# A change to a kernel

A Trainium2 kernel in raw Bass. Each change is traced through the code before it is run; then its result is given, and at the end why.

## The inputs

From the reference program:

~~~python
D_MODEL = 1024
BATCH = 1
SEQ = 512
DEPTH = 1
DEC_BATCH = 1
DEC_SEQ = 64
PAST_LEN = 256
CHUNK = 64
D_CONV = D_MODEL
CONV_A_WIDTH = 3
N_HEADS = 8
HEAD_K = 128
HEAD_V = 128
KEY_DIM = N_HEADS * HEAD_K
VAL_DIM = N_HEADS * HEAD_V
QKV_DIM = 2 * KEY_DIM + VAL_DIM
CONV_B_WIDTH = 4
D_FF = 4 * D_MODEL
N_ADA = 6
EPS = 1e-6
IN_SPLITS = (D_CONV, D_CONV, D_CONV, KEY_DIM, KEY_DIM, VAL_DIM, VAL_DIM, N_HEADS, N_HEADS, D_MODEL, D_MODEL)
D_IN = sum(IN_SPLITS)
kernel_name = 'hybrid_shortconv_gdn_stream_step'
_drawn_inputs = setup_inputs
def setup_inputs(seed: int = 0) -> dict:
    key = jax.random.key(seed)
    ks = jax.random.split(key, 32)
    nrm = lambda k, shape, s: jax.random.normal(k, shape, jnp.float32) * s
    L = DEPTH
    dt = jnp.exp(jax.random.uniform(ks[20], (L, N_HEADS), jnp.float32, np.log(1e-3), np.log(1e-1)))
    return {
        'x_prompt': nrm(ks[0], (BATCH, SEQ, D_MODEL), 1.0),
        'x_sample': nrm(ks[1], (DEC_BATCH, DEC_SEQ, D_MODEL), 1.0),
        'cache_conv_a': nrm(ks[2], (L, DEC_BATCH, CONV_A_WIDTH - 1, D_CONV), 1.0),
        'cache_conv_qkv': nrm(ks[3], (L, DEC_BATCH, CONV_B_WIDTH - 1, QKV_DIM), 1.0),
        'state_delta': nrm(ks[4], (L, DEC_BATCH, N_HEADS, HEAD_K, HEAD_V), 0.1),
        'c_prompt': nrm(ks[5], (BATCH, D_MODEL), 1.0),
        'c_sample': nrm(ks[6], (DEC_BATCH, D_MODEL), 1.0),
        'ada_w': nrm(ks[7], (L, D_MODEL, N_ADA * D_MODEL), D_MODEL ** -0.5),
        'ada_b': nrm(ks[8], (L, N_ADA * D_MODEL), 0.02),
        'norm1_g': 1.0 + nrm(ks[9], (L, D_MODEL), 0.02),
        'norm2_g': 1.0 + nrm(ks[10], (L, D_MODEL), 0.02),
        'w_in': nrm(ks[11], (L, D_MODEL, D_IN), D_MODEL ** -0.5),
        'conv_a_w': nrm(ks[12], (L, CONV_A_WIDTH, D_CONV), CONV_A_WIDTH ** -0.5),
        'conv_qkv_w': nrm(ks[13], (L, CONV_B_WIDTH, QKV_DIM), CONV_B_WIDTH ** -0.5),
        'a_log': jnp.log(jax.random.uniform(ks[14], (L, N_HEADS), jnp.float32, 1.0, 16.0)),
        'dt_bias': dt + jnp.log(-jnp.expm1(-dt)),
        'out_norm_g': 1.0 + nrm(ks[15], (L, HEAD_V), 0.02),
        'w_a_out': nrm(ks[16], (L, D_CONV, D_MODEL), D_CONV ** -0.5),
        'w_b_out': nrm(ks[17], (L, VAL_DIM, D_MODEL), VAL_DIM ** -0.5),
        'w_o': nrm(ks[18], (L, D_MODEL, D_MODEL), D_MODEL ** -0.5),
        'w_ff1': nrm(ks[19], (L, D_MODEL, D_FF), D_MODEL ** -0.5),
        'w_ff2': nrm(ks[21], (L, D_FF, D_MODEL), D_FF ** -0.5),
        'final_ada_w': nrm(ks[22], (D_MODEL, 2 * D_MODEL), D_MODEL ** -0.5),
        'final_ada_b': nrm(ks[23], (2 * D_MODEL,), 0.02),
        'final_norm_g': 1.0 + nrm(ks[24], (D_MODEL,), 0.02),
    }
def setup_inputs(seed=0):
    import zlib
    import numpy as np
    out = dict(_drawn_inputs(seed))
    spreads = {}
    factors = {'norm2_g': 4.569,
     'out_norm_g': 22.59,
     'final_norm_g': 28.458,
     'final_ada_b': 3.03,
     'cache_conv_a': 5.16}
    for name, (base, spread) in spreads.items():
        noise = np.random.default_rng([zlib.crc32(name.encode()), seed]).standard_normal(out[name].shape)
        drawn = base * np.exp(spread * noise) if base else spread * noise
        out[name] = __import__('jax').numpy.asarray(drawn.astype(out[name].dtype))
    for name, factor in factors.items():
        out[name] = (out[name] * factor).astype(out[name].dtype)
    return out
~~~

## The kernel

This version passes the check below. Parts that the changes do not touch are left out, as marked.

~~~python
import concourse.bass as bass
from concourse import mybir
from concourse.bass import ds
F32 = mybir.dt.float32
F32R = mybir.dt.float32r
ALU = mybir.AluOpType
ACT = mybir.ActivationFunctionType
P = 128
D = 1024
KT = D // P
TP, TS = 512, 64
T = TP + TS
HALF = T // 2
CH = 64
NCH = T // CH
H = 8
HP = H // 2
WA, WB = 3, 4
LEVELS = 6
NEXP = 5
EPS = 1e-6
NQKV = 24
DFF = 4096
C_PB, C_PC, C_PH, C_QKV, C_Z, C_AB, C_GA, C_GB = 0, 1024, 2048, 3072, 6144, 7168, 7184, 8208
N_QKV, N_MIX, N_TAIL, N_WA, N_WB, N_WO, N_FF = 0, 24, 56, 72, 80, 88, 96
# ... lines 26 to 39 left out
    def link(self, ins):
        ins.then_inc(self.sem, 1)
        self.n += 1
        self.wait()
    def wait(self):
        self.eng.wait_ge(self.sem, self.base + self.n)
    def note(self, ins):
        ins.then_inc(self.sem, 1)
        self.n += 1
    def loop(self, i, per):
        self.base, self.start, self.per = self.base + self.n + i * per, self.base + self.n, per
        self.n = 0
    def end(self, passes):
        assert self.n == self.per, (self.n, self.per)
        self.base, self.n = self.start + passes * self.per, 0
def whole(eng, value):
    return value if isinstance(value, int) else eng.compute_val(value)
def build(nc, t_in, t_out):
    SB0 = -(-nc.sbuf_base // 32) * 32
    cur = [SB0]
    def sb(name, shape, dt=F32, at=None):
        size = 4
        for s in shape[1:]:
            size *= s
        size = -(-size // 32) * 32
        if at is None:
            at = cur[0]
            cur[0] += size
        return nc.alloc_sbuf_tensor_at(name, shape, dt, offset=at)
    def region(size):
        at = cur[0]
# ... lines 71 to 74 left out
    xT = sb("xT", [P, KT, T], at=r_x)
    a_hi = sb("a_hi", [P, KT, T], F32R)
    a_lo = sb("a_lo", [P, KT, T], F32R)
# ... lines 78 to 81 left out
    qkv = sb("qkv", [P, NQKV, T], at=r_q)
    Q, K, V = qkv[:, 0:8, :], qkv[:, 8:16, :], qkv[:, 16:24, :]
# ... lines 84 to 92 left out
    ident = sb("ident", [P, P])
    ones = sb("ones", [P, P])
    id64 = sb("id64", [P, CH])
    neg = sb("neg", [P, CH])
    lvl = sb("lvl", [P, LEVELS, CH])
    vecs = sb("vecs", [P, NVEC])
    mod = sb("mod", [P, 4, 16, 2])
    scales = sb("scales", [P, 3, KT, 2])
    rows = sb("rows", [P, T])
# ... lines 102 to 108 stand in the diff
    xp = sb("xp", [P, 2, 584], at=r_xp)
    r_acc = region(2 * 584 * 4)
    acc = sb("acc", [P, 2, 584], at=r_acc)
    r_ds = cur[0]
# ... lines 113 to 116 left out
    vrows = sb("vrows", [P, 3, P], at=r_ds + 26624)
    mrow = sb("mrow", [P, 512], at=r_ds + 28160)
# ... lines 119 to 138 stand in the diff
    AS = 3
    ada_w = sb("ada_w", [P, AS, 2 * D], at=r_ds)
    rs = sb("rs", [P, 2, T], at=r_ds + 24576)
    og = [sb("og_0", [P, T], at=r_rows), sb("og_1", [P, T], at=r_ds + 29184)]
# ... lines 143 to 153 stand in the diff
        ab_split ab_hi_done ab_ready ab_rows tok_t tok_done spilled x_back_in
# ... lines 155 to 163 left out
    S = {n: nc.alloc_semaphore(n) for n in names}
# ... lines 165 to 167 left out
    A = t_in
    w_in, w_a, w_b, w_o = A["w_in"][0], A["w_a_out"][0], A["w_b_out"][0], A["w_o"][0]
    w_ff1, w_ff2 = A["w_ff1"][0], A["w_ff2"][0]
    def wt(w, col, row=0):
        return w.rearrange("(k p) n -> p k n", p=P)[:, ds(row, KT) if not isinstance(row, int) else slice(row, row + KT),
                                                    ds(col, P)]
# ... lines 174 to 180 left out
    def _(sp):
# ... lines 182 to 208 left out
        def load(n, group, j, src):
            if not (isinstance(group, int) and group == 0):
                value = whole(sp, n - 3)
                sp.wait_ge(S["zeros_ready"], 1)
                sp.wait_ge(S["w_lo_done"], value)
            sp.dma_start(w_raw[:, j, :, :], src).then_inc(raw_full[j], 16)
        for j in range(4):
            load(j, 0, j, wt(w_in, C_QKV + j * P))
        sp.wait_ge(S["xt_done"], KT)
        sp.dma_start(x_spill, xT[:, :, :]).then_inc(S["spilled"], 16)
# ... lines 219 to 228 stand in the diff
            with sp.Fori(0, 2) as i:
# ... lines 230 to 249 left out
    def _(pool):
        ch = Chain(pool, S["pool_own"])
# ... lines 252 to 259 left out
        ch.link(pool.affine_select(out=ident[:, :], in_=ident[:, :], compare_op=ALU.not_equal, fill=1.0, base=0,
                                   pattern=[[-1, P]], channel_multiplier=1))
# ... lines 262 to 300 left out
                pool.tensor_copy(xp[:, b, 515:518], cache_v[:, n, :]).then_inc(S["pads_done"], 1)
                pool.wait_ge(S["bank_free"], n + 1 + 2)
                pool.tensor_copy(tails_v[:, 0, n, :], xp[:, b, 512:515])
                pool.tensor_copy(tails_v[:, 1, n, :], xp[:, b, 579:582]).then_inc(S["tails_done"], 1)
# ... lines 305 to 307 left out
        def pads(i):
            value = whole(pool, i + 1)
            pool.wait_ge(S["vecs_done"], 1)
            pool.wait_ge(S["prod_free"], value)
            pool.memset(acc[:, 0, 0:2], 0.0)
            pool.tensor_copy(acc[:, 0, 514:516], cache_a[:, i, :]).then_inc(S["pads_a"], 1)
        def tails_of(i):
# ... lines 315 to 325 stand in the diff
            pool.wait_ge(S["at_done"], c + 1)
            for l in range(LEVELS):
                if l == 3:
                    pool.wait_ge(S["mt_done"], c + 1)
                elif l > 3:
                    pool.wait_ge(S["p1_ready"], c * NEXP + (l - 3))
                m = lvl[:, l, :].unsqueeze(1).to_broadcast([P, HP, CH])
# ... lines 333 to 344 stand in the diff
        chunk_blocks(KT)
        pool.wait_ge(S["s_done"], NCH + 1)
        pool.dma_start(t_out["s_s"][0, 0].rearrange("h k v -> k h v"), st[:, :, :]).then_inc(S["s_out"], 16)
        def ada_load(m):
# ... lines 349 to 351 left out
            src = ada_v[:, k, 2 * D * r:2 * D * (r + 1)] if r < 3 else fin_v[:, k, :]
# ... lines 353 to 372 left out
    def _(pe):
        T_ = nc.tensor
# ... lines 375 to 388 left out
                last.then_inc(S["tile_done"], 1)
# ... lines 390 to 443 left out
        pe.wait_ge(S["ab_rows"], 1)
        pe.wait_ge(S["row_a"], 3)
# ... lines 446 to 464 stand in the diff
                pe.wait_ge(S["sq_ready"], 2 * c + g + 1)
                last = T_.matmul(bank[:, :], ones[:, :], sq[:, g], start=True, stop=True)
            last.then_inc(S["ss_ready"], 1)
        def turn(c):
            pe.wait_ge(S["kq_done"], c + 1)
            pe.wait_ge(S["vc_done"], c + 1)
            for hp in range(HP):
                T_.transpose(B0[:, hp * P:(hp + 1) * P], kq[:, 0, 2 * hp:2 * hp + 2, :].rearrange("p h i -> p (h i)"), ident[:, :])
# ... lines 473 to 479 stand in the diff
        def first_inverse(c):
            value = whole(pe, c + 1)
            pe.wait_ge(S["pool_ready"], 1)
            pe.wait_ge(S["mt_done"], value)
# ... lines 484 to 486 left out
        def step_p(c, l):
            block_of = whole(pe, c * LEVELS + l + 1)
            sem, value = (S["m0_done"], c + 1) if l == 1 else (S["m_done"], c * NEXP + l - 1)
            value = whole(pe, value)
            pe.wait_ge(S["pool_ready"], 1)
            pe.wait_ge(S["nb_done"], block_of)
            pe.wait_ge(sem, value)
            for p, hp, h, b in heads:
                last = T_.matmul(B3[b, hp * CH:(hp + 1) * CH], nb[b, l % 3, hp, :], mm[b, 0, hp, :],
                                 start=True, stop=True)
            last.then_inc(S["p1_ready"], 1)
        def step_x(c, l):
            if l == 1:
                pe.wait_ge(S["at_done"], c + 1)
            value = whole(pe, c * NEXP + l)
            pe.wait_ge(S["pool_ready"], 1)
            pe.wait_ge(S["p1_done"], value)
            for p, hp, h, b in heads:
                if l < NEXP:
                    T_.matmul(B2[b, hp * CH:(hp + 1) * CH], mm[b, 1, hp, :], p1[b, hp, :], start=True, stop=True)
# ... lines 507 to 528 stand in the diff
            pe.wait_ge(S["qd_done"], c + 1)
            for p, hp, h, b in heads:
                bank = (B0, B1)[p]
# ... lines 532 to 534 left out
            for p, hp, h, b in heads:
                bank = (B2, B3)[p]
                last = T_.matmul(bank[:, hp * P:(hp + 1) * P], kdt[b, hp, :], vn[b, hp, :], start=True, stop=True)
            last.then_inc(S["ds_ready"], 1)
        def mixed(n0, c, own):
# ... lines 540 to 581 stand in the diff
        def ada_late(r, k):
# ... lines 583 to 651 left out
    def _(act):
        AC = nc.scalar.activation
        ch = Chain(act, S["act_own"])
        def w_split(n, group, j):
            act.wait_ge(raw_full[j], 16 * (group + 1))
            AC(w_hi[:, j % 2, :, :], w_raw[:, j, :, :], ACT.Copy).then_inc(S["w_hi_done"], 1)
        def bank(b):
# ... lines 659 to 662 left out
        for g, name in enumerate(("c_p", "c_s")):
            a0 = VEC[name][0]
            last = AC(c_act[:, :, g], vecs[:, a0:a0 + KT], ACT.Silu)
# ... lines 666 to 674 stand in the diff
            else:
                act.wait_ge(S["pool_ready"], 1)
            AC(acc[:, b, 0:T], xT[:, f, :], ACT.Square).then_inc(S["sq_done"], 1)
        def rstd(out, banks, name, n, scale):
# ... lines 679 to 684 left out
        def ada_rows(bk, dst, n, r):
            act.wait_ge(S["ada0_used"] if r == 0 else S["ada_used"], n)
            AC(dst[:, :], bk[:, :], ACT.Copy).then_inc(S["ada_row_sb"], 1)
# ... lines 688 to 726 stand in the diff
            act.wait_ge(S["tile_done"], n + 1)
            if also:
# ... lines 729 to 736 stand in the diff
            ch.wait()
# ... lines 738 to 752 stand in the diff
            q_v = Q.rearrange("p (hp e) t -> p e hp t", e=2)
# ... lines 754 to 758 left out
        with act.Fori(0, KT) as i:
            n0 = N_MIX + 4 * i
            ch.loop(i, 2)
            chunk_norms(i)
# ... lines 763 to 776 stand in the diff
            ch.end(KT)
        chunk_norms(KT)
        act.wait_ge(S["kq_done"], NCH)
        act.wait_ge(S["vc_done"], NCH)
        for j in range(4):
            n, t = N_TAIL + j, j // 2
            if j % 2 == 0:
                evac(n, 0, V[:, t, :], ACT.Copy)
# ... lines 785 to 791 stand in the diff
        for t in range(2):
            act.wait_ge(S["bank_free"], N_TAIL + 4 + 2)
            AC(V[:, t, :], V[:, t, :], ACT.Silu).then_inc(S["z_done"], 1)
# ... lines 795 to 810 left out
        act.wait_ge(S["tile_done"], N_WA)
# ... lines 812 to 852 left out
        for t in range(KT):
            n, b = N_WO + t, t % 2
            evac(n, b, xp[:, b, 0:T], also="tmp_free", value=16 + t + 1)
# ... lines 856 to 864 stand in the diff
                    n, b, t = n0 + 4 * i + j, j % 2, 4 * i + j
# ... lines 866 to 897 left out
    def _(dve):
        V_ = nc.vector
        TT, TS_, STT = V_.tensor_tensor, V_.tensor_scalar, V_.scalar_tensor_tensor
        ch = Chain(dve, S["dve_own"])
        GR = ((0, slice(0, TP)), (1, slice(TP, T)))
        def lo_split(n, j):
            dve.wait_ge(S["w_hi_done"], n + 1)
            TT(w_lo[:, j % 2, :, :], w_raw[:, j, :, :], w_hi[:, j % 2, :, :].bitcast(F32), ALU.subtract)\
                .then_inc(S["w_lo_done"], 1)
        dve.wait_ge(S["vecs_t"], 1)
# ... lines 908 to 913 stand in the diff
            src = bk.rearrange("p (s j q) -> p j s q", s=4, j=4)[:, :, :, 0:2]
# ... lines 915 to 923 left out
        dve.wait_ge(S["mod_done"], 1)
# ... lines 925 to 988 stand in the diff
        dve.wait_ge(S["tok_done"], 1)
        V_.memset(bias[:, 7:8], 0.0).then_inc(S["u_done"], 1)
        par = [(p, slice(64 * p, 64 * p + 64)) for p in range(2)]
# ... lines 992 to 1032 stand in the diff
            TT(mm[:, g:2], mm[:, g:2], B2[:, g * HP * CH:].rearrange("p (g h i) -> p g h i", h=HP, i=CH), ALU.add)\
                .then_inc(S["m_done"], 1)
            dve.wait_ge(S["m_done"], c * NEXP + l)
        def state(c):
            dve.wait_ge(S["ds_ready"], c + 1)
            for h in range(H):
                hp, bk = h // 2, (B2, B3)[h % 2]
                last = STT(st[:, h, :], st[:, h, :], eg[:, h, CH - 1:CH], bk[:, hp * P:(hp + 1) * P], ALU.mult, ALU.add)
            last.then_inc(S["s_done"], 1)
            dve.wait_ge(S["s_done"], c + 2)
        c0 = VEC["conv_a_w"][0]
        caw = vecs[:, c0:c0 + WA * KT].rearrange("p (j n) -> p j n", j=WA)
# ... lines 1045 to 1062 stand in the diff
            step_add(i, 3)
# ... lines 1064 to 1075 stand in the diff
        chunk_decay(KT)
# ... lines 1077 to 1088 stand in the diff
        with dve.Fori(1, KT // 2 - 1) as i:
            for j in range(4):
# ... lines 1091 to 1149 left out
        for t in range(KT):
# ... lines 1151 to 1157 left out
            if t == 2:
                ch.link(columns(2, B3, "ada_b", 32))
                scale_of(1, 2, 0, "norm2_g").then_inc(S["mod_done"], 1)
                dve.wait_ge(S["mod_done"], 3)
# ... lines 1162 to 1168 stand in the diff
                    n, b, t = n0 + 4 * i + j, j % 2, 4 * i + j
                    dve.wait_ge(S["bank_free"], n + 1 + 2)
                    STT(acc[:, b, 0:T], xp[:, b, 0:T], 0.0, xp[:, b, 0:T], ALU.max, ALU.mult).then_inc(S["tmp_free"], 1)
# ... lines 1172 to 1236 left out
~~~

## The check

Each version is built for the chip and then run in the instruction-level simulator with its race detector on. The run must end, and the outputs must be finite and agree with the reference within bounds. A version can fail by a data race, a semaphore race, a deadlock, NaN or inf, wrong values, a read of memory that it has not written, or a refusal by the build. The simulator fills memory that was never written with NaN and refuses most reads of bytes that still belong to an earlier tile.

## Change 1, to the kernel above

~~~diff
--- before.py
+++ after.py
@@ -102,7 +102,7 @@
     r_rows = cur[0] - T * 4
     c_act = sb("c_act", [P, KT, 2])
     mrow_l = sb("mrow_l", [P, 512], at=r_rows)
-    tokv = sb("tokv", [P, NCH, 16])
+    tokv = sb("tokv", [P, NCH, 12])
     tails = sb("tails", [P, 2, (WB - 1) * NQKV + (WA - 1) * KT])
     bias = sb("bias", [P, 8])
     r_xp = region(2 * 584 * 4)
@@ -119,20 +119,19 @@
     rstd1 = sb("rstd1", [P, T], at=r_ds + 30208)
     ab_sb, ab_e, ab_sp, row_g, row_e, row_b, cmask = (sb(f"row{i}", [P, T], at=r_ds + i * T * 4) for i in range(7))
     sq = sb("sq", [P, 2, H, CH], at=r_ds)
-    vn = sb("vn", [P, HP, P], at=r_ds)
-    nw = sb("nw", [P, 2, HP, CH], at=r_ds + 2048)
     kq = sb("kq", [P, 2, H, CH], at=r_ds + 4096)
+    vn = sb("vn", [P, HP, P], at=r_ds + 4096)
     vc = sb("vc", [P, H, CH], at=r_ds + 8192)
     qd = sb("qd", [P, H, CH], at=r_ds + 8192)
-    eg = sb("eg", [P, H, CH], at=r_ds + 10240)
-    dec = sb("dec", [P, HP, CH], at=r_ds + 12288)
-    decb = sb("decb", [P, HP, CH], at=r_ds + 13312)
-    p1 = sb("p1", [P, HP, CH], at=r_ds + 13312)
-    at_ = sb("at", [P, HP, CH], at=r_ds + 14336)
-    qkt = sb("qkt", [P, HP, CH], at=r_ds + 15360)
-    nb = sb("nb", [P, 3, HP, CH], at=r_ds + 16384)
-    mm = sb("mm", [P, 2, HP, CH], at=r_ds + 19456)
-    kbe = sb("kbe", [P, HP, P], at=r_ds + 21504)
+    decs = sb("decs", [P, 2, HP, CH], at=r_ds + 10240)
+    dec, decb = decs[:, 0], decs[:, 1]
+    p1 = sb("p1", [P, HP, CH], at=r_ds + 11264)
+    at_ = sb("at", [P, HP, CH], at=r_ds + 12288)
+    qkt = sb("qkt", [P, HP, CH], at=r_ds + 13312)
+    nb = sb("nb", [P, 3, HP, CH], at=r_ds + 14336)
+    mm = sb("mm", [P, 2, HP, CH], at=r_ds + 17408)
+    egs = sb("egs", [P, 2, H, CH], at=r_ds + 19456)
+    eg, kbe = egs[:, 0], egs[:, 1]
     kdt = sb("kdt", [P, HP, P], at=r_ds + 23552)
     vb = sb("vb", [P, HP, P], at=r_ds + 25600)
     st = sb("st", [P, H, P], at=r_ds + 27648)
@@ -143,11 +142,14 @@
     rstd2 = sb("rstd2", [P, T], at=r_ds + 24576)
     tail_rows = [sb(f"tail_rows{g}", [P, P], at=r_ds + 29184 + 512 * g) for g in range(2)]
     assert r_ds + 32512 <= nc.sbuf_usable_end, (r_ds + 32512, nc.sbuf_usable_end)
+    norm_buf = [xp[:, 0, 0:T], xp[:, 1, 0:T], acc[:, 0, 0:T], acc[:, 1, 0:T]]
     gp = nc.alloc_psum_tensor("gp", [P, 4, 512], F32)
     dp = nc.alloc_psum_tensor("dp", [P, 4, 512], F32)
     B0, B1, B2, B3 = (dp[:, i, :] for i in range(4))
     x_spill = nc.dram_tensor("x_spill", [P, KT, T], F32, kind="Internal").ap()
-    names = """rows_in x_in ab_in s_in s_out pool_ready consts zeros_ready
+    gate_e = nc.dram_tensor("gate_e", [NCH, 2, H, CH], F32, kind="Internal").ap()
+    gate_g = nc.dram_tensor("gate_g", [NCH, 2, 2, HP, CH], F32, kind="Internal").ap()
+    names = """gates_spilled gates_in kbe_done ks_ready rhs_done rows_in x_in ab_in s_in s_out pool_ready consts zeros_ready
         dve_own act_own pool_own
         vecs_t vecs_done xt_ready xt_done sq_done ss_all rstd_done t_done hi_split h_ready c_act ada0_used row_v row_a
         ada_rows ada_row_sb ada_t mod_done ada_used
@@ -219,10 +221,35 @@
         with sp.Fori(1, NQKV // 4) as i:
             for j in range(4):
                 load(4 * i + j, i, j, wt(w_in, C_QKV + j * P + i * (4 * P)))
+        sp.wait_ge(S["ab_rows"], 1)
+        sp.wait_ge(S["row_a"], 3)
+        for e in range(2):
+            for q in range(2):
+                sp.dma_start(gate_g[:, e, q].rearrange("c m i -> m c i"),
+                             rows[32 * q + e:32 * q + H:2, :].rearrange("p (c i) -> p c i", c=NCH))\
+                    .then_inc(S["gates_spilled"], 16)
+        for q, src in enumerate((row_e[0:H, :], rows[96:96 + H, :])):
+            sp.dma_start(gate_e[:, q].rearrange("c h i -> h c i"), src.rearrange("p (c i) -> p c i", c=NCH))\
+                .then_inc(S["gates_spilled"], 16)
+        sp.wait_ge(S["gates_spilled"], 96)
+        def gates(c):
+            value = whole(sp, c + 1)
+            sp.wait_ge(S["zeros_ready"], 1)
+            sp.wait_ge(S["s_done"], value)
+            for e in range(2):
+                src = gate_g[ds(c, 1), e].rearrange("o q m i -> o (q m i)").to_broadcast([CH, 2 * HP * CH])
+                sp.dma_start(decs[64 * e:64 * e + 64, :, :, :].rearrange("p q m i -> p (q m i)"), src)\
+                    .then_inc(S["gates_in"], 16)
+            src = gate_e[ds(c, 1)].rearrange("o q h i -> o (q h i)").to_broadcast([P, 2 * H * CH])
+            sp.dma_start(egs[:, :, :, :].rearrange("p q h i -> p (q h i)"), src).then_inc(S["gates_in"], 16)
         with sp.Fori(0, KT) as i:
             for j, c in enumerate((C_PC, C_PH, C_PB, C_GA)):
                 load(N_MIX + 4 * i + j, i + 6, j, wt(w_in, c + i * P))
-        with sp.Fori(0, KT // 2) as i:
+            gates(i)
+        for j, c in enumerate((C_Z, C_GB, C_Z + P, C_GB + P)):
+            load(N_TAIL + j, N_TAIL // 4, j, wt(w_in, c))
+        gates(KT)
+        with sp.Fori(1, KT // 2) as i:
             for j, c in enumerate((C_Z, C_GB, C_Z + P, C_GB + P)):
                 load(N_TAIL + 4 * i + j, i + 14, j, wt(w_in, c + i * (2 * P)))
         def group8(n0, w, col=0, row=0):
@@ -315,11 +342,13 @@
             pool.wait_ge(S["prod_done"], i + 1)
             pool.tensor_copy(tails_a[:, 0, i, :], acc[:, 0, 512:514])
             pool.tensor_copy(tails_a[:, 1, i, :], acc[:, 0, 578:580]).then_inc(S["tails_done"], 1)
-        def chunk_first(c):
-            pool.wait_ge(S["s_done"], c + 1)
+        def chunk_squares(c):
             cols = ds(c * CH, CH)
             pool.tensor_tensor(sq[:, 0], K[:, :, cols], K[:, :, cols], ALU.mult).then_inc(S["sq_ready"], 1)
             pool.tensor_tensor(sq[:, 1], Q[:, :, cols], Q[:, :, cols], ALU.mult).then_inc(S["sq_ready"], 1)
+        def chunk_values(c):
+            cols = ds(c * CH, CH)
+            pool.wait_ge(S["o_free"], c + 1)
             pool.tensor_tensor(vc[:, :, :], V[:, :, cols], ones[:, 0:CH].unsqueeze(1).to_broadcast([P, H, CH]), ALU.mult)\
                 .then_inc(S["vc_done"], 1)
         def chunk_blocks(c):
@@ -333,12 +362,18 @@
                 pool.tensor_tensor(nb[:, l % 3], at_[:, :, :], m, ALU.mult).then_inc(S["nb_done"], 1)
         pool.wait_ge(S["conv_done"], NQKV)
         pool.wait_ge(S["acc_free"], NQKV + 2)
+        pool.wait_ge(S["ab_rows"], 1)
+        pool.wait_ge(S["row_a"], 3)
+        chunk_squares(0)
         with pool.Fori(0, KT) as i:
             pads(i)
-            chunk_first(i)
+            chunk_values(i)
             chunk_blocks(i)
+            pool.wait_ge(S["kq_done"], i + 1)
+            chunk_squares(i + 1)
             tails_of(i)
-        chunk_first(KT)
+        chunk_values(KT)
+        pool.wait_ge(S["s_done"], KT + 1)
         pool.dma_start(t_out["s_p"][0, 0].rearrange("h k v -> k h v"), st[:, :, :]).then_inc(S["s_out"], 16)
         pool.wait_ge(S["s_out"], 16)
         pool.dma_start(st[:, :, :], A["state_delta"][0, 0].rearrange("h k v -> k h v")).then_inc(S["s_in"], 16)
@@ -446,19 +481,11 @@
         pe.wait_ge(S["pool_ready"], 1)
         for c in range(NCH):
             for p in range(2):
-                sel = ident[:, :].rearrange("p (q r) -> p q r", q=4)[:, :, p:H:2]
-                last = T_.matmul(B2[64 * p:64 * p + 64, 16 * c:16 * c + 16], rows[:, c * CH:(c + 1) * CH], sel,
+                sel = ident[:, :].rearrange("p (q r) -> p q r", q=4)[:, 0:3, p:H:2]
+                last = T_.matmul(B2[64 * p:64 * p + 64, 12 * c:12 * c + 12], rows[:, c * CH:(c + 1) * CH], sel,
                                  start=True, stop=True)
         last.then_inc(S["tok_t"], 1)
-        pe.wait_ge(S["tok_done"], 1)
         heads = [(p, hp, 2 * hp + p, slice(64 * p, 64 * p + 64)) for hp in range(HP) for p in range(2)]
-        def bcast(c):
-            pe.wait_ge(S["s_done"], c + 1)
-            for q, bank in ((0, B2), (32, B3)):
-                for h in range(H):
-                    last = T_.matmul(bank[:, h * CH:(h + 1) * CH], ident[:, q + h:q + h + 1].to_broadcast([P, P]),
-                                     rows[:, ds(c * CH, CH)], start=True, stop=True)
-            last.then_inc(S["bc_ready"], 1)
         def squares(c):
             pe.wait_ge(S["o_free"], c + 1)
             for g, bank in enumerate((B0, B1)):
@@ -473,7 +500,6 @@
             for hp in range(HP):
                 last = T_.transpose(B1[:, hp * P:(hp + 1) * P], vc[:, 2 * hp:2 * hp + 2, :].rearrange("p h i -> p (h i)"), ident[:, :])
             last.then_inc(S["tr_ready"], 1)
-            pe.wait_ge(S["dd_done"], c + 1)
             for p, hp, h, b in heads:
                 last = T_.matmul(B2[b, hp * P:(hp + 1) * P], kq[:, 0, h, :], kq[:, :, h, :], start=True, stop=True)
             last.then_inc(S["kkqk_ready"], 1)
@@ -507,22 +533,24 @@
                 last = T_.matmul(B2[b, (HP + hp) * CH:(HP + hp + 1) * CH], p1[b, hp, :], mm[b, 1, hp, :],
                                  start=True, stop=True)
             last.then_inc(S["x_ready"], 1)
-        def w_product(c):
-            pe.wait_ge(S["m_done"], (c + 1) * NEXP)
-            pe.wait_ge(S["tokmul_done"], c + 1)
-            for p, hp, h, b in heads:
-                bank = (B0, B1)[p]
-                last = T_.matmul(bank[:, hp * CH:(hp + 1) * CH], kbe[b, hp, :], mm[b, 1, hp, :], start=True, stop=True)
-            last.then_inc(S["wt_ready"], 1)
-        def v_product(c):
+        def s_product(c):
             value = whole(pe, c + 1)
             pe.wait_ge(S["pool_ready"], 1)
-            pe.wait_ge(S["nw_done"], value)
+            pe.wait_ge(S["kbe_done"], value)
+            pe.wait_ge(S["s_done"], value)
+            pe.wait_ge(S["tokmul_done"], value)
             if isinstance(c, int):
                 pe.wait_ge(S["s_in"], 16)
             for p, hp, h, b in heads:
-                T_.matmul(B3[b, hp * P:(hp + 1) * P], mm[b, 1, hp, :], vb[b, hp, :], start=True, stop=False)
-                last = T_.matmul(B3[b, hp * P:(hp + 1) * P], nw[:, p, hp, :], st[:, h, :], start=False, stop=True)
+                last = T_.matmul(B0[b, hp * P:(hp + 1) * P], kbe[:, h, :], st[:, h, :], start=True, stop=True)
+            last.then_inc(S["ks_ready"], 1)
+        def v_product(c):
+            value, inverse = whole(pe, c + 1), whole(pe, (c + 1) * NEXP)
+            pe.wait_ge(S["pool_ready"], 1)
+            pe.wait_ge(S["m_done"], inverse)
+            pe.wait_ge(S["rhs_done"], value)
+            for p, hp, h, b in heads:
+                last = T_.matmul(B3[b, hp * P:(hp + 1) * P], mm[b, 1, hp, :], vb[b, hp, :], start=True, stop=True)
             last.then_inc(S["vn_ready"], 1)
         def o_product(c):
             pe.wait_ge(S["vn_done"], c + 1)
@@ -540,42 +568,38 @@
             def part(k0, k1):
                 j = k0 // KT
                 products(n0 + j, j % 2, a_hi, a_lo, k0=k0 % KT, k1=k1 - j * KT)
-            bcast(c)
-            part(0, 2)
             squares(c)
-            part(2, 8)
-            part(8, 9)
+            part(0, 8)
             turn(c)
-            part(9, 11)
+            part(8, 11)
             first_inverse(c)
-            part(11, 13)
+            part(11, 12)
             step_p(c, 1)
+            part(12, 13)
+            step_x(c, 1)
+            s_product(c)
             part(13, 14)
-            step_x(c, 1)
-            part(14, 16)
             step_p(c, 2)
+            part(14, 15)
+            step_x(c, 2)
+            part(15, 16)
             part(16, 17)
-            step_x(c, 2)
-            part(17, 19)
             step_p(c, 3)
-            part(19, 20)
+            part(17, 18)
             step_x(c, 3)
-            part(20, 22)
+            part(18, 20)
             step_p(c, 4)
-            part(22, 23)
+            part(20, 21)
             step_x(c, 4)
+            part(21, 23)
+            step_p(c, 5)
             part(23, 24)
-            part(24, 25)
-            step_p(c, 5)
-            part(25, 26)
             step_x(c, 5)
-            part(26, 28)
-            w_product(c)
-            part(28, 29)
+            part(24, 26)
             v_product(c)
-            part(29, 30)
+            part(26, 27)
             o_product(c)
-            part(30, 32)
+            part(27, 32)
         with pe.Fori(0, KT) as i:
             mixed(N_MIX + 4 * i, i, None)
         mixed(N_TAIL, KT, None)
@@ -666,9 +690,6 @@
         last.then_inc(S["c_act"], 1)
         for f in range(KT):
             b = f % 2
-            act.wait_ge(S["xt_ready"], f + 1)
-            AC(xT[:, f, 0:TP], gp[:, 2 * b, 0:TP], ACT.Copy)
-            AC(xT[:, f, TP:T], gp[:, 2 * b + 1, 0:TS], ACT.Copy).then_inc(S["xt_done"], 1)
             act.wait_ge(S["xt_done"], f + 1)
             if f >= 2:
                 act.wait_ge(S["ss_all"], f - 1)
@@ -688,39 +709,60 @@
         ada_rows(B1, mrow, KT, 0)
         act.wait_ge(S["ab_in"], 64)
         AC(ab_hi[:, :, :], ab_raw[:, :, :], ACT.Copy).then_inc(S["ab_hi_done"], 1)
-        for f in range(KT):
-            act.wait_ge(S["t_done"], f + 1)
-            AC(a_hi[:, f, :], xp[:, f % 2, 0:T], ACT.Copy).then_inc(S["hi_split"], 1)
+        def modulated(k, r, b0):
+            for f in range(KT):
+                act.wait_ge(S["t_done"], k * KT + f + 1)
+                t = norm_buf[f % 4]
+                for g, c in ((0, slice(0, TP)), (1, slice(TP, T))):
+                    ch.note(AC(t[:, c], t[:, c], ACT.Identity, scale=scales[:, k, f, g:g + 1],
+                               bias=mod[:, r, b0 + f, g:g + 1]))
+                ch.wait()
+                AC(a_hi[:, f, :], t, ACT.Copy).then_inc(S["hi_split"], 1)
+        modulated(0, 0, 0)
         for j in range(2):
             w_split(j, 0, j)
-        act.wait_ge(S["ab_ready"], 1)
-        ch.note(AC(ab_sb[0:CH, 0:HALF], B1[0:CH, 0:HALF], ACT.Copy))
-        ch.link(AC(ab_sb[0:CH, HALF:T], B2[0:CH, 0:HALF], ACT.Copy))
-        ch.note(AC(ab_sb[0:32, :], ab_sb[0:32, :], ACT.Identity, bias=bias[0:32, 0:1]))
-        ch.note(AC(ab_sb[32:CH, :], ab_sb[32:CH, :], ACT.Copy, scale=-1.0))
-        ch.link(AC(bias[0:H, 4:5], bias[0:H, 1:2], ACT.Exp))
-        ch.link(AC(ab_e[0:CH, :], ab_sb[0:CH, :], ACT.Abs))
-        ch.link(AC(ab_e[0:CH, :], ab_e[0:CH, :], ACT.Exp, scale=-1.0))
-        AC(ab_e[0:CH, :], ab_e[0:CH, :], ACT.Ln, bias=ones[0:CH, 0:1])
-        AC(bias[0:H, 5:6], bias[0:H, 4:5], ACT.Copy, scale=-1.0).then_inc(S["row_a"], 1)
-        act.wait_ge(S["row_v"], 1)
-        AC(rows[32:32 + H, :], ab_sp[32:32 + H, :], ACT.Exp, scale=-1.0)
-        AC(row_b[0:H, :], ab_sp[32:32 + H, :], ACT.Exp, scale=-1.0)
-        act.wait_ge(S["row_v"], 2)
-        AC(row_e[0:H, :], rows[0:H, :], ACT.Exp).then_inc(S["row_a"], 1)
-        AC(rows[64:64 + H, :], row_g[0:H, :], ACT.Exp).then_inc(S["row_a"], 1)
-        with act.Fori(0, NQKV // 4) as i:
+        def gates(part):
+            if part == 0:
+                act.wait_ge(S["ab_ready"], 1)
+                ch.note(AC(ab_sb[0:CH, 0:HALF], B1[0:CH, 0:HALF], ACT.Copy))
+                ch.link(AC(ab_sb[0:CH, HALF:T], B2[0:CH, 0:HALF], ACT.Copy))
+                ch.note(AC(ab_sb[0:32, :], ab_sb[0:32, :], ACT.Identity, bias=bias[0:32, 0:1]))
+                ch.link(AC(ab_sb[32:CH, :], ab_sb[32:CH, :], ACT.Copy, scale=-1.0))
+            elif part == 1:
+                ch.note(AC(bias[0:H, 4:5], bias[0:H, 1:2], ACT.Exp))
+                ch.link(AC(ab_e[0:CH, :], ab_sb[0:CH, :], ACT.Abs))
+                ch.link(AC(ab_e[0:CH, :], ab_e[0:CH, :], ACT.Exp, scale=-1.0))
+                AC(ab_e[0:CH, :], ab_e[0:CH, :], ACT.Ln, bias=ones[0:CH, 0:1])
+                AC(bias[0:H, 5:6], bias[0:H, 4:5], ACT.Copy, scale=-1.0).then_inc(S["row_a"], 1)
+            elif part == 2:
+                act.wait_ge(S["row_v"], 1)
+                AC(rows[32:32 + H, :], ab_sp[32:32 + H, :], ACT.Exp, scale=-1.0)
+                AC(row_b[0:H, :], ab_sp[32:32 + H, :], ACT.Exp, scale=-1.0)
+                act.wait_ge(S["row_v"], 2)
+                AC(row_e[0:H, :], rows[0:H, :], ACT.Exp).then_inc(S["row_a"], 1)
+                AC(rows[64:64 + H, :], row_g[0:H, :], ACT.Exp).then_inc(S["row_a"], 1)
+        def qkv_in(n, group, j):
+            b = j % 2
+            act.wait_ge(S["tile_done"], n + 1)
+            act.wait_ge(S["tails_done"], n + 1)
+            AC(xp[:, b, 3:3 + HALF], gp[:, 2 * b, 0:HALF], ACT.Copy)
+            AC(xp[:, b, 3 + HALF:3 + TP], gp[:, 2 * b + 1, 0:TP - HALF], ACT.Copy)
+            AC(xp[:, b, 6 + TP:6 + T], gp[:, 2 * b + 1, TP - HALF:HALF], ACT.Copy).then_inc(S["bank_free"], 1)
+            w_split(n + 2, group + (j + 2) // 4, (j + 2) % 4)
+        def qkv_out(n, b):
+            act.wait_ge(S["conv_done"], n + 1)
+            AC(qkv[:, n, 0:TP], acc[:, b, 0:TP], ACT.Silu)
+            AC(qkv[:, n, TP:T], acc[:, b, TP + 3:T + 3], ACT.Silu).then_inc(S["acc_free"], 1)
+        for n in range(4):
+            qkv_in(n, 0, n)
+            if n:
+                qkv_out(n - 1, (n - 1) % 2)
+            gates(n)
+        with act.Fori(1, NQKV // 4) as i:
             for j in range(4):
-                n, b = 4 * i + j, j % 2
-                act.wait_ge(S["tile_done"], n + 1)
-                act.wait_ge(S["tails_done"], n + 1)
-                AC(xp[:, b, 3:3 + HALF], gp[:, 2 * b, 0:HALF], ACT.Copy)
-                AC(xp[:, b, 3 + HALF:3 + TP], gp[:, 2 * b + 1, 0:TP - HALF], ACT.Copy)
-                AC(xp[:, b, 6 + TP:6 + T], gp[:, 2 * b + 1, TP - HALF:HALF], ACT.Copy).then_inc(S["bank_free"], 1)
-                w_split(n + 2, i + (j + 2) // 4, (j + 2) % 4)
-                act.wait_ge(S["conv_done"], n + 1)
-                AC(qkv[:, n, 0:TP], acc[:, b, 0:TP], ACT.Silu)
-                AC(qkv[:, n, TP:T], acc[:, b, TP + 3:T + 3], ACT.Silu).then_inc(S["acc_free"], 1)
+                qkv_in(4 * i + j, i, j)
+                qkv_out(4 * i + j - 1, (j - 1) % 2)
+        qkv_out(NQKV - 1, 1)
         def free(n, group, j):
             w_split(n + 2, group + (j + 2) // 4, (j + 2) % 4)
         def evac(n, b, out, func=ACT.Copy, scale=1.0, also=None, value=0):
@@ -729,8 +771,6 @@
                 act.wait_ge(S[also], value)
             AC(halves(out), bank(b), func, scale=scale).then_inc(S["bank_free"], 1)
         def chunk_norms(c):
-            act.wait_ge(S["bc_ready"], c + 1)
-            AC(eg[:, :, :], B2.rearrange("p (h i) -> p h i", h=H), ACT.Exp).then_inc(S["eg_done"], 1)
             act.wait_ge(S["ss_ready"], c + 1)
             for g, bk in enumerate((B0, B1)):
                 ch.note(AC(sq[:, g], bk.rearrange("p (h i) -> p h i", h=H), ACT.Ln, bias=bias[:, 2:3]))
@@ -738,15 +778,11 @@
             AC(sq[:, 0], sq[:, 0], ACT.Exp, scale=-0.5)
             AC(sq[:, 1], sq[:, 1], ACT.Exp, scale=-0.5, bias=bias[:, 3:4]).then_inc(S["rkq_done"], 1)
             act.wait_ge(S["dd_done"], c + 1)
-            AC(dec[:, :, :], dec[:, :, :], ACT.Exp).then_inc(S["dec_done"], 1)
+            AC(dec, dec, ACT.Exp).then_inc(S["dec_done"], 1)
         def step_copy(c, l):
             act.wait_ge(S["p1_ready"], c * NEXP + l)
             AC(p1[:, :, :], B3[:, 0:HP * CH].rearrange("p (h i) -> p h i", h=HP), ACT.Copy).then_inc(S["p1_done"], 1)
         def chunk_out(c):
-            act.wait_ge(S["wt_ready"], c + 1)
-            for p, bk in enumerate((B0, B1)):
-                last = AC(nw[:, p], bk[:, 0:HP * CH].rearrange("p (h i) -> p h i", h=HP), ACT.Copy, scale=-1.0)
-            last.then_inc(S["nw_done"], 1)
             act.wait_ge(S["vn_ready"], c + 1)
             AC(vn[:, :, :], B3.rearrange("p (h v) -> p h v", h=HP), ACT.Copy).then_inc(S["vn_done"], 1)
             act.wait_ge(S["o_ready"], c + 1)
@@ -763,14 +799,14 @@
             evac(n0, 0, xp[:, 0, 0:T], also="u_done", value=i + 1)
             free(n0, 6 + i, 0)
             step_copy(i, 1)
+            step_copy(i, 2)
             evac(n0 + 1, 1, xp[:, 1, 0:T])
             free(n0 + 1, 6 + i, 1)
-            step_copy(i, 2)
             step_copy(i, 3)
             step_copy(i, 4)
+            step_copy(i, 5)
             evac(n0 + 2, 0, xp[:, 0, 0:T], also="prod_done", value=i + 1)
             free(n0 + 2, 6 + i, 2)
-            step_copy(i, 5)
             chunk_out(i)
             evac(n0 + 3, 1, xT[:, i, :])
             free(n0 + 3, 6 + i, 3)
@@ -785,7 +821,7 @@
             else:
                 evac(n, 1, K[:, t, :], ACT.Copy)
             free(n, 14, j)
-            for l in {0: (1,), 1: (2, 3, 4), 2: (5,), 3: ()}[j]:
+            for l in {0: (1, 2), 1: (3, 4, 5), 2: (), 3: ()}[j]:
                 step_copy(KT, l)
             if j == 2:
                 chunk_out(KT)
@@ -856,9 +892,7 @@
             free(n, 22 + t // 4, t % 4)
             squared(t, n, 0)
         rstd(rstd2[:, :], (B0, B1), "ss_all", KT + 1, 1.0 / D).then_inc(S["rstd_done"], 1)
-        for f in range(KT):
-            act.wait_ge(S["t_done"], KT + f + 1)
-            AC(a_hi[:, f, :], xp[:, f % 2, 0:T], ACT.Copy).then_inc(S["hi_split"], 1)
+        modulated(1, 1, KT)
         def ff1(q, n0):
             with act.Fori(0, 2) as i:
                 for j in range(4):
@@ -908,6 +942,11 @@
         V_.tensor_copy(vecs[:, :], B0[:, 0:NVEC]).then_inc(S["vecs_done"], 1)
         dve.wait_ge(S["vecs_done"], 1)
         V_.memset(B1, 0.0).then_inc(S["ada_row_sb"], 1)
+        for f in range(KT):
+            b = f % 2
+            dve.wait_ge(S["xt_ready"], f + 1)
+            V_.tensor_copy(xT[:, f, 0:TP], gp[:, 2 * b, 0:TP])
+            V_.tensor_copy(xT[:, f, TP:T], gp[:, 2 * b + 1, 0:TS]).then_inc(S["xt_done"], 1)
         def columns(r, bk, bias_name, b0):
             dve.wait_ge(S["ada_t"], r + 1)
             a0 = VEC[bias_name][0] + b0
@@ -925,64 +964,63 @@
         dve.wait_ge(S["rstd_done"], 1)
         dve.wait_ge(S["ab_hi_done"], 1)
         TT(ab_lo[:, :, :], ab_raw[:, :, :], ab_hi[:, :, :].bitcast(F32), ALU.subtract).then_inc(S["ab_split"], 1)
-        def modulate(f, rstd, k, r, b0):
-            t = xp[:, f % 2, 0:T]
-            if f >= 2:
-                dve.wait_ge(S["h_ready"], k * KT + f - 1)
-            ch.link(TT(t, xT[:, f, :], rstd[:, :], ALU.mult))
-            for g, c in GR:
-                last = TS_(xp[:, f % 2, c], xp[:, f % 2, c], scales[:, k, f, g:g + 1], mod[:, r, b0 + f, g:g + 1],
-                           ALU.mult, ALU.add)
-            last.then_inc(S["t_done"], 1)
-        def low(f, n):
-            dve.wait_ge(S["hi_split"], n + f + 1)
-            TT(a_lo[:, f, :], xp[:, f % 2, 0:T], a_hi[:, f, :].bitcast(F32), ALU.subtract).then_inc(S["h_ready"], 1)
-        def norm(rstd, k, r, b0):
-            for f in range(KT):
-                modulate(f, rstd, k, r, b0)
-                if f:
-                    low(f - 1, k * KT)
-            low(KT - 1, k * KT)
-        norm(rstd1, 0, 0, 0)
+        def norm(rstd, k):
+            for f in range(KT + 2):
+                if f < KT:
+                    TT(norm_buf[f % 4], xT[:, f, :], rstd[:, :], ALU.mult).then_inc(S["t_done"], 1)
+                if f >= 2:
+                    dve.wait_ge(S["hi_split"], k * KT + f - 1)
+                    TT(a_lo[:, f - 2, :], norm_buf[(f - 2) % 4], a_hi[:, f - 2, :].bitcast(F32), ALU.subtract)\
+                        .then_inc(S["h_ready"], 1)
+                    dve.wait_ge(S["h_ready"], k * KT + f - 1)
+        norm(rstd1, 0)
         for j in range(2):
             lo_split(j, j)
         dve.wait_ge(S["h_ready"], KT)
         ch.link(V_.memset(xp[:, :, 0:3], 0.0))
-        dve.wait_ge(S["row_a"], 1)
-        ch.note(V_.memset(cmask[0:H, :], 1.0))
-        ch.link(STT(ab_sp[0:CH, :], ab_sb[0:CH, :], 0.0, ab_e[0:CH, :], ALU.max, ALU.add))
-        ch.note(V_.memset(cmask[0:H, :].rearrange("p (c i) -> p c i", i=CH)[:, :, 0:1], 0.0))
-        TS_(row_g[0:H, :], ab_sp[0:H, :], bias[0:H, 5:6], None, ALU.mult).then_inc(S["row_v"], 1)
-        dve.wait_ge(S["row_v"], 1)
-        ch.wait()
-        ch.link(V_.tensor_tensor_scan(rows[0:H, :], cmask[0:H, :], row_g[0:H, :], 0.0, ALU.mult, ALU.add))
-        rv = rows[0:H, :].rearrange("p (c i) -> p c i", i=CH)
-        TT(row_g[0:H, :].rearrange("p (c i) -> p c i", i=CH), rv[:, :, CH - 1:CH].to_broadcast([H, NCH, CH]), rv,
-           ALU.subtract).then_inc(S["row_v"], 1)
-        dve.wait_ge(S["row_a"], 2)
-        TT(rows[96:96 + H, :], row_e[0:H, :], row_b[0:H, :], ALU.mult).then_inc(S["ab_rows"], 1)
+        def gates(part):
+            if part == 1:
+                dve.wait_ge(S["row_a"], 1)
+                ch.note(V_.memset(cmask[0:H, :], 1.0))
+                ch.link(STT(ab_sp[0:CH, :], ab_sb[0:CH, :], 0.0, ab_e[0:CH, :], ALU.max, ALU.add))
+                ch.note(V_.memset(cmask[0:H, :].rearrange("p (c i) -> p c i", i=CH)[:, :, 0:1], 0.0))
+                TS_(row_g[0:H, :], ab_sp[0:H, :], bias[0:H, 5:6], None, ALU.mult).then_inc(S["row_v"], 1)
+                dve.wait_ge(S["row_v"], 1)
+                ch.wait()
+                ch.link(V_.tensor_tensor_scan(rows[0:H, :], cmask[0:H, :], row_g[0:H, :], 0.0, ALU.mult, ALU.add))
+                rv = rows[0:H, :].rearrange("p (c i) -> p c i", i=CH)
+                TT(row_g[0:H, :].rearrange("p (c i) -> p c i", i=CH), rv[:, :, CH - 1:CH].to_broadcast([H, NCH, CH]),
+                   rv, ALU.subtract).then_inc(S["row_v"], 1)
+            elif part == 2:
+                dve.wait_ge(S["row_a"], 2)
+                TT(rows[96:96 + H, :], row_e[0:H, :], row_b[0:H, :], ALU.mult).then_inc(S["ab_rows"], 1)
         c0 = VEC["conv_qkv_w"][0]
         cw = vecs[:, c0:c0 + WB * NQKV].rearrange("p (j n) -> p j n", j=WB)
         W = TP + 3 + TS
-        with dve.Fori(0, NQKV // 4) as i:
-            ch.loop(i, 12)
+        def conv(n, j):
+            b = j % 2
+            dve.wait_ge(S["bank_free"], n + 1 + 2)
+            lo_split(n + 2, (j + 2) % 4)
+            dve.wait_ge(S["pads_done"], n + 1)
+            dve.wait_ge(S["acc_free"], n + 1)
+            ch.link(TS_(acc[:, b, 0:W], xp[:, b, 0:W], cw[:, 0, ds(n, 1)], None, ALU.mult))
+            for tap in range(1, WB):
+                ins = STT(acc[:, b, 0:W], xp[:, b, tap:tap + W], cw[:, tap, ds(n, 1)], acc[:, b, 0:W],
+                          ALU.mult, ALU.add)
+                if tap < WB - 1:
+                    ch.link(ins)
+                else:
+                    ins.then_inc(S["conv_done"], 1)
+        for n in range(4):
+            conv(n, n)
+            gates(n)
+        with dve.Fori(1, NQKV // 4) as i:
+            ch.loop(i - 1, 12)
             for j in range(4):
-                n, b = 4 * i + j, j % 2
-                dve.wait_ge(S["bank_free"], n + 1 + 2)
-                lo_split(n + 2, (j + 2) % 4)
-                dve.wait_ge(S["pads_done"], n + 1)
-                dve.wait_ge(S["acc_free"], n + 1)
-                ch.link(TS_(acc[:, b, 0:W], xp[:, b, 0:W], cw[:, 0, ds(n, 1)], None, ALU.mult))
-                for tap in range(1, WB):
-                    ins = STT(acc[:, b, 0:W], xp[:, b, tap:tap + W], cw[:, tap, ds(n, 1)], acc[:, b, 0:W],
-                              ALU.mult, ALU.add)
-                    if tap < WB - 1:
-                        ch.link(ins)
-                    else:
-                        ins.then_inc(S["conv_done"], 1)
-            ch.end(NQKV // 4)
+                conv(4 * i + j, j)
+            ch.end(NQKV // 4 - 1)
         dve.wait_ge(S["tok_t"], 1)
-        V_.tensor_copy(tokv[:, :, :], B2[:, 0:NCH * 16].rearrange("p (c q) -> p c q", q=16)).then_inc(S["tok_done"], 1)
+        V_.tensor_copy(tokv[:, :, :], B2[:, 0:NCH * 12].rearrange("p (c q) -> p c q", q=12)).then_inc(S["tok_done"], 1)
         dve.wait_ge(S["ab_rows"], 1)
         dve.wait_ge(S["row_a"], 3)
         V_.memset(st[:, :, :], 0.0).then_inc(S["s_done"], 1)
@@ -992,41 +1030,39 @@
         def tok(c, q, n):
             return tokv[:, c, 4 * q:4 * q + 4].unsqueeze(2).to_broadcast([P, HP, n])
         def chunk_decay(c):
-            dve.wait_ge(S["eg_done"], c + 1)
-            v2 = B2.rearrange("p (h e i) -> p e h i", h=HP, e=2)
-            v3 = B3.rearrange("p (h e i) -> p e h i", h=HP, e=2)
-            for p, b in par:
-                ch.note(TT(dec[b], v2[b, p], tok(c, 0, CH)[b], ALU.subtract))
-            ch.wait()
-            TT(dec[:, :, :], dec[:, :, :], neg[:, :].unsqueeze(1).to_broadcast([P, HP, CH]), ALU.add)\
+            dve.wait_ge(S["gates_in"], 48 * (c + 1))
+            ch.link(TT(dec, dec, tok(c, 0, CH), ALU.subtract))
+            TT(dec, dec, neg[:, :].unsqueeze(1).to_broadcast([P, HP, CH]), ALU.add)\
                 .then_inc(S["dd_done"], 1)
             dve.wait_ge(S["rkq_done"], c + 1)
             cols = ds(c * CH, CH)
             TT(kq[:, 0], K[:, :, cols], sq[:, 0], ALU.mult)
             TT(kq[:, 1], Q[:, :, cols], sq[:, 1], ALU.mult).then_inc(S["kq_done"], 1)
             dve.wait_ge(S["dec_done"], c + 1)
-            for p, b in par:
-                last = TT(decb[b], dec[b], v3[b, p], ALU.mult)
-            last.then_inc(S["decb_done"], 1)
+            TT(decb, dec, decb, ALU.mult).then_inc(S["decb_done"], 1)
             dve.wait_ge(S["decb_done"], c + 1)
+        def chunk_tokens(c):
             dve.wait_ge(S["kq_done"], c + 1)
-        def chunk_tokens(c):
+            TT(kbe, kq[:, 0], kbe, ALU.mult).then_inc(S["kbe_done"], 1)
             dve.wait_ge(S["tr_ready"], c + 1)
-            TT(qd[:, :, :], kq[:, 1], eg[:, :, :], ALU.mult).then_inc(S["qd_done"], 1)
+            TT(qd[:, :, :], kq[:, 1], eg, ALU.mult).then_inc(S["qd_done"], 1)
             dve.wait_ge(S["kkqk_ready"], c + 1)
             v = B2.rearrange("p (h e i) -> p h e i", h=HP, e=2)
-            TT(at_[:, :, :], v[:, :, 0, :], decb[:, :, :], ALU.mult)
-            TT(qkt[:, :, :], v[:, :, 1, :], dec[:, :, :], ALU.mult).then_inc(S["at_done"], 1)
+            TT(at_[:, :, :], v[:, :, 0, :], decb, ALU.mult)
+            TT(qkt[:, :, :], v[:, :, 1, :], dec, ALU.mult).then_inc(S["at_done"], 1)
             k_v, v_v = (x.rearrange("p (h d) -> p h d", h=HP) for x in (B0, B1))
-            TT(kbe[:, :, :], k_v, tok(c, 3, P), ALU.mult)
             TT(kdt[:, :, :], k_v, tok(c, 2, P), ALU.mult)
-            TT(vb[:, :, :], v_v, tok(c, 1, P), ALU.mult).then_inc(S["tokmul_done"], 1)
             dve.wait_ge(S["nb_done"], c * LEVELS + 1)
             TT(mm[:, 1], nb[:, 0], id64[:, :].unsqueeze(1).to_broadcast([P, HP, CH]), ALU.add).then_inc(S["mt_done"], 1)
+            TT(vb[:, :, :], v_v, tok(c, 1, P), ALU.mult).then_inc(S["tokmul_done"], 1)
             dve.wait_ge(S["m0_ready"], c + 1)
             V_.tensor_copy(mm[:, 0], B3[:, 0:HP * CH].rearrange("p (h i) -> p h i", h=HP)).then_inc(S["m0_done"], 1)
             dve.wait_ge(S["mt_done"], c + 1)
             dve.wait_ge(S["m0_done"], c + 1)
+        def rhs(c):
+            dve.wait_ge(S["ks_ready"], c + 1)
+            TT(vb[:, :, :], vb[:, :, :], B0.rearrange("p (h d) -> p h d", h=HP), ALU.subtract)\
+                .then_inc(S["rhs_done"], 1)
         def step_add(c, l):
             dve.wait_ge(S["x_ready"], c * NEXP + l)
             g = 0 if l < NEXP else 1
@@ -1045,18 +1081,19 @@
         WM = TP + 2 + TS
         with dve.Fori(0, KT) as i:
             n0 = N_MIX + 4 * i
-            ch.loop(i, 4)
+            ch.loop(i, 3)
             chunk_decay(i)
             lo_split(n0 + 2, 2)
             chunk_tokens(i)
             step_add(i, 1)
+            rhs(i)
+            step_add(i, 2)
             dve.wait_ge(S["bank_free"], n0 + 1 + 3)
             dve.wait_ge(S["pads_a"], i + 1)
             dve.wait_ge(S["tails_done"], 2 + NQKV + i)
             TT(acc[:, 0, 2:2 + TP], xp[:, 0, 0:TP], xp[:, 1, 0:TP], ALU.mult)
             TT(acc[:, 0, 4 + TP:4 + T], xp[:, 0, TP:T], xp[:, 1, TP:T], ALU.mult).then_inc(S["prod_done"], 1)
             lo_split(n0 + 3, 3)
-            step_add(i, 2)
             dve.wait_ge(S["prod_done"], i + 1)
             ch.link(TS_(acc[:, 1, 0:WM], acc[:, 0, 0:WM], caw[:, 0, ds(i, 1)], None, ALU.mult))
             ch.link(STT(acc[:, 1, 0:WM], acc[:, 0, 1:1 + WM], caw[:, 1, ds(i, 1)], acc[:, 1, 0:WM], ALU.mult, ALU.add))
@@ -1064,12 +1101,12 @@
             STT(acc[:, 1, 0:WM], acc[:, 0, 2:2 + WM], caw[:, 2, ds(i, 1)], acc[:, 1, 0:WM], ALU.mult, ALU.add)\
                 .then_inc(S["prod_free"], 1)
             step_add(i, 4)
+            step_add(i, 5)
             dve.wait_ge(S["bank_free"], n0 + 2 + 3)
             dve.wait_ge(S["prod_free"], i + 2)
             TT(U[:, i, 0:TP], acc[:, 1, 0:TP], xp[:, 0, 0:TP], ALU.mult)
             TT(U[:, i, TP:T], acc[:, 1, TP + 2:T + 2], xp[:, 0, TP:T], ALU.mult).then_inc(S["u_done"], 1)
             lo_split(n0 + 4, 0)
-            step_add(i, 5)
             state(i)
             lo_split(n0 + 5, 1)
             ch.end(KT)
@@ -1077,12 +1114,13 @@
         lo_split(N_TAIL + 2, 2)
         chunk_tokens(KT)
         step_add(KT, 1)
+        dve.wait_ge(S["s_in"], 16)
+        rhs(KT)
+        step_add(KT, 2)
         lo_split(N_TAIL + 3, 3)
-        for l in (2, 3, 4):
+        for l in (3, 4, 5):
             step_add(KT, l)
         lo_split(N_TAIL + 4, 0)
-        step_add(KT, 5)
-        dve.wait_ge(S["s_in"], 16)
         state(KT)
         lo_split(N_TAIL + 5, 1)
         V_.memset(B2, 0.0).then_inc(S["ada_row_sb"], 1)
@@ -1162,7 +1200,7 @@
                 V_.memset(B2, 0.0).then_inc(S["ada_row_sb"], 1)
         dve.wait_ge(S["rstd_done"], 2)
         dve.wait_ge(S["tmp_free"], 2 + 3 * KT)
-        norm(rstd2, 1, 1, KT)
+        norm(rstd2, 1)
         def ff1(q, n0):
             with dve.Fori(0, 2) as i:
                 for j in range(4):
~~~

### Trace

1. Hunks in order.
- tokv goes from 16 to 12 columns per chunk.
- The r_ds overlay is re-laid: vn over kq, decs = dec+decb, egs = eg+kbe, nw gone.
- norm_buf is added over xp and acc. DRAM gate_e and gate_g and five semaphores are added.
- SP spills the gate rows and refetches them per chunk. The tail's first loads are peeled.
- Pool splits chunk_first into chunk_squares (one chunk ahead) and chunk_values.
- PE drops bcast and w_product, adds s_product into B0, and reorders the parts.
- ACT takes the modulation, loses the xT copies, and interleaves gates with QKV.
- DVE gains the xT copies and rhs, and its chain counts change.

2. Overlay bytes from r_ds: sq 0–4096, kq 4096–8192, vn 4096–6144, vc/qd 8192–10240, decs 10240–12288, p1 11264–12288, at 12288, qkt 13312, nb 14336–17408, mm 17408–19456, egs 19456–23552, kdt to 25600, vb to 27648, st to 31744. The assert stays at 32512, and tokv shrinks. Intended overlaps are vn/kq[:,0], qd/vc and p1/decb. The gate rows end at 16128, with row_e at 9216–11520.

3. Does Pool's vc(0) write hit row_e while SP's spill still reads it? chunk_values(0) waits only on `o_free` and what precedes it, not gates_spilled. Pool has, however, waited `conv_done` 24. conv(23) first runs `lo_split(n + 2, ...)` = 25, which needs w_hi_done 26, hence w_split(25), hence raw_full for load 25. SP issues load 25 only after `sp.wait_ge(S["gates_spilled"], 96)`. The six spills give 6*16 = 96, so the reads have landed and the chain closes. The same chain covers sq. decs is written by SP itself after that wait, and row_b's last reader is behind ab_rows.

4. Can the SP wait stall QKV? ab_rows comes from gates(2), after conv(2), while loads through 23 need only w_lo_done 20. No cycle. ACT gates(2) needs row_v 1 and 2 from DVE gates(1), which needs row_a 1 from ACT gates(1). That is consistent.

5. Shapes of the spill: dest [4,9,64], source rows at 32q+e step 2, four partitions in dim 0. decs at partitions 64e holds heads 2m+e, matching the parity layout of the old B2/B3 slices. egs q=0 is exp(G) from row_e, q=1 is rows 96, their product with beta. The Trainium skill's SBUF page restricts compute operands to one-row steps in dim 0; this is a DMA with its partitions in dim 0, and the DMA rule concerns later dims.

6. Fetch ordering: gates(c) waits s_done c+1. The st memset gives 1 and each state adds one. gates(0) waits 1, gates(4) 5, gates(8) 9. Three DMAs give 48, and DVE waits 48(c+1). Chunk c+1's DMAs start only after state(c), behind that wait, so partial increments of different chunks cannot mix, the hazard the DMA page warns of. Readers of eg, kbe, dec and p1 all precede s_done: s_product through ks_ready, step_x through x_ready.

7. Could gates(i) block loads that DVE needs first? Iteration 1 needs tiles 30 and 31, loaded before gates(1); lo_split(32) comes at its end, after the fetch. In the tail 56–59 precede gates(8), and 60 is split after step 5. No cycle.

8. vn over kq[:,0]: kq readers are turn's transposes, kkqk, and the kbe multiply. vn_ready follows rhs_done, ks_ready, kbe_done. vn's readers finish before ds_ready, state, and the next kq write. vc(c+1) over qd waits `o_free` c+2, after o_ready, so qd has been read.

9. sq prefetch: chunk_squares(i+1) waits kq_done i+1, DVE's last read of sq. PE asks sq_ready 2c+g+1. Last trip reads columns 512–576, inside T. ACT overwrites K and V only after kq_done 9 and vc_done 9.

10. s_product: lhsT kbe[:,h,:] is [128,64], st[:,h,:] is [128,128], output 64 partitions by 128 columns, filling B0's 512. tokmul_done orders it after kdt's read of B0 and vb's read of B1. rhs rereads vb on DVE; the VectorE page says a drain is not visibility. ks_ready follows tokmul_done through PE, so that read is ordered. o_product rewrites B0 after vn_done, itself after rhs_done. Algebra: M(vb − kbe·S) equals the former M·vb plus nw·S.

11. B2 in turn lost the dd_done wait. kq_done c+1 comes later on DVE than state(c−1), which waited on s_done. At c=0 it follows the tokv copy and its tok_done wait. B3 in first_inverse waits mt_done, later still.

12. Part order: 0–8, 8–11, 11–12, … 15–16, 16–17, … 23–24, 24–26, 26–27, 27–32, contiguous. ACT's step copies 1 and 2 precede evac n0+1, and PE issues step_p(2) before part 16. Copies 3–5 precede evac n0+2, and step_p(5) precedes part 24. DVE does add 1, rhs, add 2 before the product, then 3, 4, 5. The tail has the same pattern. No circular wait appears.

13. Chains: DVE mix loop has one link in chunk_decay plus two taps, 3 = per. The QKV loop has 4*3 = 12 with `ch.loop(i - 1, 12)` and five passes. ACT keeps two notes in the mix loop.

14. norm: writing slot f%4 at f=4 follows DVE's h_ready wait of f=2, value 1, so slot 0 was read. hi_split at f=9 waits 8. At k=1 the waits become 9 to 16. ACT's in-place modulation waits t_done, issued behind mod_done, then ch.wait, then the hi copy. acc's earlier squares are consumed before rstd_done. conv starts after h_ready KT.

15. QKV pipelining: qkv_in(n) writes xp[b] after qkv_out(n−2), which waited conv_done n−1. acc_free for conv(n) is qkv_out(n−2). w_hi reuse follows tile_done n+1. Pool's wait before `xp[:, b, 515:518]` is left out.

16. tokv: sel gives 3*4 = 12 columns, 108 in all; tok q is only 0, 1, 2. The xT copies on DVE read two PSUM banks after xt_ready and precede columns, which depends on ACT's later ada rows. The PE waits there are left out.

17. Weighing: no fault found. The riskiest new access is vc over row_e during the spill, closed by `sp.wait_ge(S["gates_spilled"], 96)` ahead of load 25, which conv_done 24 requires. Remaining doubt lies in the omitted Pool and PE waits and in the strided spill. The forecast is a pass.

Verdict before the run: it passes the check (chance of passing: 79 in 100).

### Result

The version passed the check.

## Why change 1 passed

A near version failed with a data race:

~~~text
RaceCondition: Single-core race (core 0)
READ(kq_98) without proper synchronization with prior op WRITE(kq_98) which is DVE instruction #174, but this READ is only synchronized with DVE instructions through #173.
Prior Instruction I-8612 : DVE TensorTensor out=[dt.float32@kq_98_set:[[1024, 128], [1, 512]]] in=[dt.float32@qkv_55_set:R[DVE_tmp_8619][[13824, 128], [576, 8], [1, 64]], dt.float32@sq_97_set:[[1024, 128], [1, 512]]] op=AluOpType.mult 
Current Instruction I-8628 : DVE TensorTensor out=[dt.float32@egs_108_set+512:[[1024, 128], [1, 512]]] in=[dt.float32@kq_98_set:[[1024, 128], [1, 512]], dt.float32@egs_108_set+512:[[1024, 128], [1, 512]]] op=AluOpType.mult  update:S[kbe_done]++1
~~~

From that version to this one (the hunks that bear on the fault; 7 others are left out):

~~~diff
--- before.py
+++ after.py
@@ -1041,7 +1041,8 @@
             dve.wait_ge(S["dec_done"], c + 1)
             TT(decb, dec, decb, ALU.mult).then_inc(S["decb_done"], 1)
-            TT(kbe, kq[:, 0], kbe, ALU.mult).then_inc(S["kbe_done"], 1)
             dve.wait_ge(S["decb_done"], c + 1)
         def chunk_tokens(c):
+            dve.wait_ge(S["kq_done"], c + 1)
+            TT(kbe, kq[:, 0], kbe, ALU.mult).then_inc(S["kbe_done"], 1)
             dve.wait_ge(S["tr_ready"], c + 1)
             TT(qd[:, :, :], kq[:, 1], eg, ALU.mult).then_inc(S["qd_done"], 1)
~~~

The easiest break is the new multiply `TT(kbe, kq[:, 0], kbe, ALU.mult)`, where DVE reads what DVE itself wrote a few instructions earlier. Two waits ahead of it keep it right: the one on `decb_done` that ends `chunk_decay`, and the first line of `chunk_tokens`: `dve.wait_ge(S["kq_done"], c + 1)`. `kq_done` rises on the `kq[:, 1]` multiply, issued after the `kq[:, 0]` one, so the wait covers both writes.

The near version put the multiply directly after the `decb` product, before any wait on `kq_done`. The message names the pair: the write of `kq_98` from `qkv_55` and `sq_97`, DVE instruction #174, and the read in I-8628, which carries `kbe_done`. It says the read is ordered only through #173. #173 is likely the `dec` addition that raises `dd_done`: `dec_done` comes from ACT, whose latest wait on DVE before it was `dd_done`, and that precedes both `kq` writes.

The deciding rule comes from the message: DVE program order does not order such a read. The VectorE page agrees that the DRAIN after every DVE op does not make a same-engine read-after-write safe. It also says one intervening DVE op removed the staleness it measured, and here the `kq[:, 1]` and `decb` products intervene; the checker still refuses. Whether the near version would read stale data on a chip was not run.

The trace in hindsight. The forecast was right. The chained orderings of steps 3, 6, 8 and 10 carried it. The same-engine hazard was tested for `vb` in step 10, by way of `tokmul_done`, but not for `kbe` reading `kq[:, 0]`; step 8 lists that multiply only as a reader, and step 17 names `vc` over `row_e` as riskiest. The waits that order this pair, on `decb_done` and on `kq_done`, are never quoted as its guard. The pass settles, in the simulator, the strided spill of step 5. Step 15's Pool wait before `xp[:, b, 515:518]` and step 16's PE waits rested on left-out lines; the run shows no fault there.

To carry over. When a change adds a DVE instruction that reads what an earlier DVE instruction wrote, find between them an explicit drain or a wait whose chain starts at that write or at a later DVE compute instruction; a wait whose chain starts at an earlier DVE instruction, as `dec_done` does here, does not cover it.
